# A change to a kernel

A Trainium2 kernel in raw Bass. Each change is traced through the code before it is run; then its result is given, and at the end why.

## The inputs

From the reference program:

~~~python
D_MODEL = 1024
BATCH = 1
SEQ = 256
DEPTH = 1
SSM_GROUP = 16
SSM_STATE = 64
SSM_WIDTH = D_MODEL // 2
SSM_GROUPS = SSM_WIDTH // SSM_GROUP
HEAD_DIM = 64
N_HEADS = D_MODEL // HEAD_DIM
N_KV = N_HEADS // 4
HPG = N_HEADS // N_KV
ATTN_WIDTH = N_HEADS * HEAD_DIM
KV_WIDTH = N_KV * HEAD_DIM
CMP_BLOCK = 32
CMP_STRIDE = 16
CMP_HIDDEN = 4 * HEAD_DIM
SLC_BLOCK = 64
SLC_TOPK = 16
WINDOW = 512
Q_CHUNK = 64
FORCED_SCORE = 1e4
IN_WIDTH = ATTN_WIDTH + 6 * KV_WIDTH + 3 * N_HEADS + SSM_WIDTH + 2 * D_MODEL
N_GROUPS = 4
EXP_PER_GROUP = 8
N_EXPERTS = N_GROUPS * EXP_PER_GROUP
TOPK_IN_GROUP = 2
D_EXPERT = D_MODEL // 4
MOE_BLOCK = 128
EPS = 1e-6
NEG = -1e30
GRID_W = 64
CTX_LEN = 256
NA_HEADS = 8
NA_WIN_R = 8
NA_WIN_C = 16
GQA_HEADS = 8
GQA_KV_HEADS = 2
Q_BLOCK = 128
ROPE_THETA = 10000.0
N_EXPERTS_2 = 32
TOP_K = 4
D_FF = D_MODEL
SWIGLU_LIMIT = 7.0
SWIGLU_ALPHA = 1.702
EXPERT_BLOCK = 128
NORM_EPS = 1e-6
NA_WIDTH = NA_HEADS * HEAD_DIM
IN_COLS = sum(IN_SPLITS)
def setup_inputs(seed=0):
    out = dict(first_inputs(seed))
    for name, value in second_inputs(seed + 1).items():
        if name != "x":
            out[name + "_2"] = value
    return out
def setup_inputs(seed=0):
    import zlib
    import numpy as np
    out = dict(_drawn_inputs(seed))
    spreads = {}
    factors = {'ada_b': 2.86,
     'norm1_g': 8.0,
     'ssm_lam_re': 8.0,
     'ssm_lam_im': 3.211,
     'ssm_log_dt': 3.302,
     'ssm_b_re': 4.525,
     'ssm_b_im': 6.224,
     'ssm_c_re': 5.281,
     'ssm_c_im': 4.282,
     'nsa_cmp_pos': 8.0,
     'norm2_g': 2.701,
     'moe_b_group': 8.0,
     'moe_b_expert': 7.041,
     'g_pre_mix_2': 2.766,
     'g_post_ffn_2': 4.008,
     'rpb_2': 4.691,
     'g_qnorm_2': 4.212,
     'g_knorm_2': 6.384,
     'b_router_2': 3.074,
     'b_gu_2': 8.0,
     'b_dn_2': 8.0}
    for name, (base, spread) in spreads.items():
        noise = np.random.default_rng([zlib.crc32(name.encode()), seed]).standard_normal(out[name].shape)
        drawn = base * np.exp(spread * noise) if base else spread * noise
        out[name] = __import__('jax').numpy.asarray(drawn.astype(out[name].dtype))
    for name, factor in factors.items():
        out[name] = (out[name] * factor).astype(out[name].dtype)
    return out
~~~

## The kernel

This version passes the check below. Parts that the changes do not touch are left out, as marked.

~~~python
from contextlib import ExitStack
import numpy as np
import concourse.bass as bass
from concourse import mybir
F32 = mybir.dt.float32
BF16 = mybir.dt.bfloat16
I32 = mybir.dt.int32
ALU = mybir.AluOpType
ACT = mybir.ActivationFunctionType
AX = mybir.AxisListType
P = 128
T = 256
D = 1024
KD = D // P
TT = T // P
HD = 64
NCMP = 15
EPS = 1e-6
NEG = -1e30
E = 32
# ... lines 21 to 30 left out
def constants():
    p = np.arange(P)
    parts = {}
    parts["ident"] = np.eye(P)
    parts["ones"] = np.ones((P, P))
# ... lines 36 to 60 left out
    at, cols = 0, []
    for name, a in parts.items():
        CONST[name] = (at, a.shape[1])
        at += a.shape[1]
        cols.append(a)
    return np.ascontiguousarray(np.concatenate(cols, 1).astype(np.float32))
# ... lines 67 to 74 left out
def tiles(I):
    dense = np.empty((len(DENSE), P, SLOT), np.float32)
    for i, (name, at, rows, n) in enumerate(DENSE):
# ... lines 78 to 83 left out
def packed(I):
# ... lines 85 to 97 left out
    for n, name in enumerate(("ssm_c_re", "ssm_c_im")):
        c = I[name].reshape(4, P, 64).transpose(1, 0, 2)
        ssm[:, 512 * n:512 * n + 512] = np.concatenate([c, c], 2).reshape(P, 512)
    for n, name in enumerate(("ssm_b_re", "ssm_b_im")):
# ... lines 102 to 110 left out
class Counts:
    def __init__(self, known):
        self.known, self.names, self.values, self.n = known, {}, {}, {}
    def mark(self, sem, key):
        name = self.names[id(sem)]
        assert (name, key) not in self.values, (name, key)
        self.n[name] = self.values[name, key] = self.n.get(name, 0) + 1
        return 1
    def nth(self, sem, key):
        return 1 if self.known is None else self.known[self.names[id(sem)], key]
def program(nc, A, const, ssm, tables, out, known):
    counts = Counts(known)
    mark, nth = counts.mark, counts.nth
    with ExitStack() as ctx:
        def sb(name, shape, dt=F32):
            return ctx.enter_context(nc.sbuf_tensor(name, shape, dt))
        def sem(name):
            return ctx.enter_context(nc.semaphore(name))
# ... lines 129 to 133 left out
        def cst(name, a=None, b=None):
            at, n = CONST[name]
            return K[:, at + (a or 0):at + (n if b is None else b)]
        packs = K[:, NCONST:NCONST + 3 * P].rearrange("p (a b) -> p a b", b=P)
        ring = sb("ring", [P, RING, SLOT])
        xT = sb("xT", [P, KD, T])
        hT = sb("hT", [P, KD, 2 * T])
        hN = sb("hN", [P, TT, D])
        cols = sb("cols", [P, 3, P])
# ... lines 143 to 155 left out
        rstd = sb("rstd", [P, 2 * T])
        rows = rstd[:, T:2 * T]
        ARENA = 16100
        arena = sb("arena", [P, ARENA])
        ps = ctx.enter_context(nc.psum_tensor("ps", [P, 8, 512], F32))
# ... lines 161 to 170 left out
        xtok = hflat[:, 0:TT * D].rearrange("p (t h c) -> p t h c", h=2, c=512)
        grow = hflat[:, 2048:3072].rearrange("p (h c) -> p h c", c=512)
        junk = hflat[:, 3072:4096].rearrange("p (h c) -> p h c", c=512)
        scaled = xT[:, :, :].rearrange("p a b -> p (a b)").rearrange("p (t h c) -> p t h c", h=2, c=512)
# ... lines 175 to 212 left out
        blocks = [[hT[:, 4 * kv + c // 4, T + (c % 4) * 64:T + (c % 4 + 1) * 64] for c in range(16)] for kv in range(2)]
        bd = carve(0, 2, 4 * P)
        cR = carve(1024, 2, 4 * P)
        bR = carve(2048, 2, 256)
        bbuf = carve(2560, 2, 256)
        LA = Lay(s_at)
        Eb = [LA(1024), LA(1024)]
        PT = [LA(1024), LA(1024)]
        sgl = LA(2, 2, T)
        mgd = hN[:, :, :].rearrange("p a b -> p (a b)").rearrange("p (k t) -> p k t", t=T)
        ctxN = hflat[:, 0:TT * D].rearrange("p (a b) -> p a b", b=D)
        yS = LA(4, T)
# ... lines 225 to 230 stand in the diff
        qbT = L2(4, T)
        kbT = L2(2, 2 * T)
        vN = L2(4, 512)
        vbN = L2(4, P)
        o2 = L2(KD, T)
        at2 = L2.at
        E2 = [L2(1024), L2(1024)]
        PT2 = [L2(1024), L2(1024)]
        nab2 = L2(8, T)
        L3 = Lay(at2)
        qbN = L3(TT, 512)
# ... lines 242 to 245 left out
        M = Lay()
# ... lines 247 to 273 left out
        crow = M(4, E)
# ... lines 275 to 278 left out
        def chunk(key, src, *shape):
            chunks.append((key, src, shape))
# ... lines 281 to 291 left out
        for i, (n, c, at) in enumerate(IN1):
# ... lines 293 to 330 left out
        for i, (key, _, _) in enumerate(chunks):
            index[key] = i if i < n1 else front2_at + i - n1
# ... lines 333 to 337 left out
        def weights(eng, key):
            i = index[key]
            eng.wait_ge(full[i % RING], 16 * (i // RING + 1))
            return slot_ap(i, chunks[i if i < n1 else i - front2_at + n1][2])
        def load(sp, key, i, src, shape):
# ... lines 343 to 352 left out
        filled = signal("psum_filled")
        emptied = signal("psum_emptied")
        vemptied = signal("psum_emptied_by_vector")
        madeV = signal("made_by_vector")
        madeA = signal("made_by_scalar")
# ... lines 358 to 377 left out
        block = ctx.enter_context(nc.Block())
        pending = [0]
        def mm(*a, start, stop, **k):
            ins = nc.tensor.matmul(*a, start=start, stop=stop, **k)
            if pending[0] and start and not stop:
                ins.then_inc(freed, pending[0])
                pending[0] = 0
            return ins
        @block.sync
        def _(sp):
            sp.dma_start(K[:, :], const[:, :]).then_inc(const_in, 16)
            for i in range(n1):
                key, src, shape = chunks[i]
                load(sp, key, i, src, shape)
                if key == ("u", 0):
# ... lines 393 to 407 left out
            for i in range(n1, len(chunks)):
                key, src, shape = chunks[i]
                at = index[key]
# ... lines 411 to 416 left out
            def load_moe2(e, wait):
                for j in range(12):
# ... lines 419 to 423 left out
                    else:
                        src = A["w_dn_2"][bass.ds(e, 1), (j - 8) * 256:(j - 7) * 256, :].rearrange("e (k p) c -> p (e k) c", p=P)
                        sp.dma_start(slot_ap(i, (2, D)), src).then_inc(full[i % RING], 16)
# ... lines 427 to 442 left out
        def _(g):
            g.wait_ge(madeA, nth(madeA, "cols"))
            for kv in range(2):
                g.wait_ge(emptied, nth(emptied, ("p1", 6 + kv)))
                for c in range(16):
# ... lines 448 to 450 left out
                    last = nc.gpsimd.tensor_scalar(b[:, 0:60].rearrange("p (g n) -> p g n", n=NCMP), src,
                                                   cols[:, 0, 72 + 16 * kv + c:73 + 16 * kv + c], None, ALU.add)
# ... lines 453 to 476 left out
        def _(pe):
            ident = cst("ident")
            ones = cst("ones")
            def occupy(bank, n, add=False):
                zeros = cst("before", 0, 1).bitcast(BF16)[:, 0:1].broadcast_to([P, 512])
                for _ in range(n):
                    nc.tensor.matmul(ps[:, bank, :], cst("ident", 0, 64).bitcast(BF16), zeros, start=not add, stop=not add,
                                     skip_group_check=True)
# ... lines 485 to 489 left out
            last.then_inc(filled, mark(filled, "cols"))
# ... lines 491 to 495 left out
            def sumsq(key, bank, sq, n=T):
                pe.wait_ge(madeA, nth(madeA, ("sq", key)))
                for k in range(KD):
                    last = mm(ps[:, bank, 0:n], ones, sq[:, k, :], start=k == 0, stop=k == KD - 1)
                last.then_inc(filled, mark(filled, ("ss", key)))
# ... lines 501 to 749 left out
            def router(n, c):
# ... lines 751 to 756 left out
                pe.wait_ge(madeA, nth(madeA, ("sq", n, c)))
# ... lines 758 to 811 left out
            for c in range(4):
                b = 2 * ((c + 1) % 2)
                if c >= 2:
                    pe.wait_ge(madeV, nth(madeV, ("mgd", c - 2)))
# ... lines 816 to 831 left out
            pe.wait_ge(madeV, nth(madeV, ("mgd", 2)))
            for c in range(4):
                w = weights(pe, ("wo", c))
                for m in range(2):
                    for k in range(KD):
                        if c == 0 and m == 0 and k == 6:
                            pe.wait_ge(madeV, nth(madeV, ("mgd", 3)))
# ... lines 839 to 845 left out
            def moe_front(n):
                router_turn(n)
                for j, bank in enumerate((0, 2, 3, 4)):
                    tt, q = j // 2, j % 2
                    for k in range(4):
                        last = transpose(ps[:, bank, k * P:(k + 1) * P], xT[:, 4 * q + k, tt * P:(tt + 1) * P])
                last.then_inc(filled, mark(filled, ("hN", n)))
                if n == 2:
                    for k in range(KD):
                        last = mm(ps[:, 5 + k // 4, (k % 4) * P:(k % 4 + 1) * P], gain[:, 0, k:k + 1].broadcast_to([P, P]), ident,
# ... lines 856 to 859 left out
                occupy(7, 13 if n == 1 else 3)
                pe.wait_ge(madeV, nth(madeV, ("chosen", n)))
                for tt in range(TT):
                    mm(ps[:, 1, 256 + tt * E:256 + (tt + 1) * E], cst("before"), Am[:, tt, :], start=True, stop=tt == 0)
                    if tt == 1:
                        mm(ps[:, 1, 256 + E:256 + 2 * E], ones, Am[:, 0, :], start=False, stop=True)
                for tt in range(TT):
                    last = mm(ps[0:1, 1, 384:384 + E], ones[:, 0:1], Am[:, tt, :], start=tt == 0, stop=tt == 1)
# ... lines 868 to 923 left out
            def down_group(it, u, s):
                w = [group_tile(it, u, 8 + x, (2, D)) for x in range(4)]
# ... lines 926 to 931 left out
            def rows2(e, j):
                i = moe2_at + j
                pe.wait_ge(full[i % RING], e * 16 + 16 * (i // RING + 1))
                return slot_ap(i, (2, D))
            def hidden2(e, u, s, xs):
                for n in range(2):
                    for r in range(2):
                        mm(ps[64 * r:64 * r + 64, 1 + n, :], esel16[u][0:96], bias16[0:96, n * D + r * 512:n * D + (r + 1) * 512],
# ... lines 940 to 961 left out
            def hidden_strips(e, u, s, xs):
                for n in range(2):
                    for x in range(4):
                        mm(ps[32 * x:32 * x + 32, 1 + n, 0:256], esel16[u][0:96, 0:MORE],
                           bias16[0:96, n * D + x * 256:n * D + (x + 1) * 256], start=True, stop=False)
# ... lines 967 to 983 left out
            def moe1():
                s, x = S[1, "first"], S[1, "more"]
                def further(it, u, p, q, b):
                    occupy(7, 6, True)
# ... lines 988 to 990 left out
                    occupy(7, 7, True)
# ... lines 992 to 995 left out
                    occupy(7, 4, True)
# ... lines 997 to 1027 left out
            def moe2():
                s, x = S[2, "first"], S[2, "more"]
                def further(it, u, e, q, b):
                    occupy(7, 9, True)
# ... lines 1032 to 1034 left out
                    occupy(7, 4, True)
                    pe.wait_ge(x["xs"], q + 1)
                    hidden_strips(e, u, x, xsM)
                    occupy(7, 7, True)
# ... lines 1039 to 1070 left out
                occupy(7, 10, True)
                pe.wait_ge(madeV, nth(madeV, ("tables", 2)))
                run_experts(pe, 2, further, first, begin)
                pe.wait_ge(s["ys"], E + 1)
                pe.wait_ge(s["spread"], E + 1)
                scatter(s, ysF, ohtF[1])
            moe_front(1)
            moe1()
            last = mm(ps[:, 0, 0:1], ones, csil[:, 0:1], start=True, stop=True)
            last.then_inc(filled, mark(filled, "moe1"))
            def context_turn(tt, bank):
                for k in range(KD):
                    last = transpose(ps[:, bank + k // 4, (k % 4) * P:(k % 4 + 1) * P], ctxN[:, tt, k * P:(k + 1) * P])
                last.then_inc(filled, mark(filled, ("ctx", tt)))
            pe.wait_ge(madeA, nth(madeA, "ctx rows"))
# ... lines 1086 to 1098 stand in the diff
                if g >= 4:
                    pe.wait_ge(emptied, nth(emptied, ("p2", g - 4)))
                turn2[0] += 1
                return g % 4, g
            def fill2(outs):
                b, g = bank2()
                if g == 1:
                    pe.wait_ge(madeA, nth(madeA, "hctx"))
                for o, lhs, rhs in outs:
                    for k in range(KD):
                        if g == 0 and k % 2 == 0:
                            pe.wait_ge(madeA, nth(madeA, ("h2", k // 2)))
                        last = mm(o(b), lhs(k), rhs(k), start=k == 0, stop=k == KD - 1)
                last.then_inc(filled, mark(filled, ("p2", g)))
            w = weights(pe, ("kvb2", 0))
# ... lines 1114 to 1117 left out
            for c in range(2):
                w = weights(pe, ("qb2", c))
# ... lines 1120 to 1122 left out
            for c in range(2):
                w = weights(pe, ("ka2", c))
# ... lines 1125 to 1127 left out
            for c in range(2):
                w = weights(pe, ("va2", c))
# ... lines 1130 to 1133 left out
            for c in range(2):
                w = weights(pe, ("qa2", c))
# ... lines 1136 to 1154 left out
            def post_squares(c):
                pe.wait_ge(madeA, nth(madeA, ("sq", "post", c)))
                for k in (2 * c, 2 * c + 1):
                    last = mm(ps[:, 0, 0:T], ones, hT[:, k, T:2 * T], start=k == 0, stop=k == KD - 1)
# ... lines 1159 to 1161 left out
            for c in range(4):
# ... lines 1163 to 1165 left out
                if c % 2 == 0:
                    oo = [weights(pe, ("oo" + x, c // 2)) for x in "ab"]
                for n in range(2):
                    for m in range(2):
                        mc = (c % 2) * 2 + m
                        for k in range(4):
                            last = mm(ps[:, b + n, m * T:(m + 1) * T], oo[n][:, k, mc * P:(mc + 1) * P], o2[:, 4 * n + k, :],
# ... lines 1173 to 1176 left out
            for c in range(4):
                w = weights(pe, ("w_o2", c))
                for m in range(2):
                    for k in range(KD):
                        if c == 0 and m == 0 and k == 6:
                            pe.wait_ge(madeV, nth(madeV, ("mgd2", 3)))
                        last = mm(ps[:, 4 + c, m * T:(m + 1) * T], w[:, k, m * P:(m + 1) * P], mgd[:, k, :],
# ... lines 1184 to 1189 left out
            occupy(6, 17)
# ... lines 1191 to 1195 left out
            last = mm(ps[:, 0, 0:1], ones, csil[:, 0:1], start=True, stop=True)
            last.then_inc(filled, mark(filled, "moe2"))
        @block.scalar
        def _(act_):
            a = nc.scalar.activation
            act_.dma_start(hN[:, :, :], A["x"].rearrange("(a p) d -> p a d", p=P)).then_inc(xin, 16)
            def copy(dst, src, scale=1.0):
                return a(dst, src, ACT.Copy, scale=scale)
            def sqrt(key, dst):
                act_.wait_ge(madeV, nth(madeV, ("var", key)))
                a(dst, dst, ACT.Sqrt).then_inc(madeA, mark(madeA, ("std", key)))
            def square(key, src):
                a(hT[:, :, T:2 * T], src, ACT.Square).then_inc(madeA, mark(madeA, ("sq", key)))
# ... lines 1209 to 1214 left out
            act_.wait_ge(filled, nth(filled, "cols"))
            copy(cols[:, :, :].rearrange("p a b -> p (a b)"), ps[:, 0, 0:3 * P])
            act_.drain()
            a(csil[:, :], cols[:, 0, 104:128], ACT.Sigmoid).then_inc(madeA, mark(madeA, "cols"))
            a(small[:, 0, :], cols[:, 2, 32:48], ACT.Exp).then_inc(madeA, mark(madeA, "dt"))
            act_.wait_ge(filled, nth(filled, "x"))
            for tt in range(TT):
                for q in range(2):
                    last = copy(xT[:, 4 * q:4 * q + 4, tt * P:(tt + 1) * P], ps[:, (1, 4)[tt] + q, :].rearrange("p (k t) -> p k t", t=P))
            act_.drain()
            square("n1", xT[:, :, :])
            act_.wait_ge(madeV, nth(madeV, "angle"))
            a(small[:, 4, :], small[:, 1, :], ACT.Exp)
            a(small[:, 5, :], small[:, 3, :], ACT.Sin, scale=SIN2PI)
            a(small[:, 6, :], small[:, 3, :], ACT.Sin, scale=SIN2PI / 2).then_inc(madeA, mark(madeA, "trig"))
            sqrt("n1", rstd[:, 0:T])
# ... lines 1231 to 1253 left out
            for k in range(5, KD):
                last = a(hT[:, k, 0:T], hT[:, k, 0:T], ACT.Identity, scale=gain[:, 0, k:k + 1], bias=mod1[:, k:k + 1])
# ... lines 1256 to 1272 left out
            def sines():
# ... lines 1274 to 1279 left out
                a(tabs[j % 2][:, 1, :], fr[j % 2], ACT.Sin, scale=SIN2PI)
                a(tabs[j % 2][:, 0, :], fr[j % 2], ACT.Sin, scale=SIN2PI / 2)
                act_.drain()
                a(tabs[j % 2][:, 0, :], tabs[j % 2][:, 0, :], ACT.Square).then_inc(madeA, mark(madeA, ("sin", j)))
                nsin[0] += 1
            two = lambda v: v.rearrange("p (a b) -> p a b", a=2)
            for i, (n, c, _) in enumerate(IN1):
# ... lines 1287 to 1339 left out
            def exp(n, i, u):
# ... lines 1341 to 1346 left out
                for s in range(ns):
                    bank, at = (2 * (i % 2) + s // 2, (s % 2) * nk) if n == 1 else (2 * (i % 2) + s, 0)
                    last = a(e_[:, s * nk:s * nk + m], ps[:, bank, at:at + m], ACT.Exp,
                             bias=stat[:, i % 2, s:s + 1], accum_out=stat[:, i % 2, 4 + s:5 + s])
# ... lines 1351 to 1361 left out
            def outs(n, i, u):
# ... lines 1363 to 1368 left out
                else:
# ... lines 1370 to 1374 left out
                    last = copy(o2[:, at:at + 4, tt * P:(tt + 1) * P], ps[:, 6, :].rearrange("p (h t) -> p h t", t=P))
                last.then_inc(emptied, mark(emptied, ("O", n, i)))
            gate_at = [0]
            def gate_products(n):
                for i in range(gate_at[0], gate_at[0] + n):
                    if i % (2 * KD) == 2 * KD - 1:
# ... lines 1381 to 1383 left out
                        dst = mgd[:, 2 * c:2 * c + 2, :] if x == 0 else hT[:, 2 * c:2 * c + 2, T:2 * T]
                        copy(dst, ps[:, 7, :].rearrange("p (m t) -> p m t", t=T)).then_inc(emptied, mark(emptied, ("gate", group)))
                gate_at[0] += n
            def attention(n, units):
# ... lines 1388 to 1390 left out
                for i, u in enumerate(units):
# ... lines 1392 to 1397 left out
            def sigmoids(key):
                act_.drain()
                a(mgd[:, :, :], mgd[:, :, :], ACT.Sigmoid)
                a(hT[:, :, T:2 * T], hT[:, :, T:2 * T], ACT.Sigmoid).then_inc(madeA, mark(madeA, key))
            def moe_front(n):
                for c in range(4):
                    act_.wait_ge(madeV, nth(madeV, ("xf", n, c)))
                    a(hT[:, 2 * c:2 * c + 2, T:2 * T], xT[:, 2 * c:2 * c + 2, :], ACT.Square).then_inc(madeA, mark(madeA, ("sq", n, c)))
                sqrt(n, stok[:, :])
                act_.wait_ge(madeV, nth(madeV, ("r", n)))
                act_.wait_ge(filled, nth(filled, ("hN", n)))
                for j, bank in enumerate((0, 2, 3, 4)):
                    tt, q = j // 2, j % 2
                    last = a(hN[:, tt, q * 512:(q + 1) * 512], ps[:, bank, :], ACT.Identity, scale=rtok[:, tt:tt + 1])
# ... lines 1412 to 1422 left out
            def moe(n):
                s, x = S[n, "first"], S[n, "more"]
                gs, sh = scales[n]
                def half_out(s, half, dst, bank):
                    for k in range(4):
                        d = 4 * half + k
                        last = a(dst[:, d, :], ps[:, bank, k * P:(k + 1) * P], ACT.Identity, scale=gs[:, d:d + 1], bias=sh[:, d:d + 1])
                    last.then_inc(s["xs"], 1)
                def block_of(s, q, onehotT, second=None):
# ... lines 1432 to 1439 left out
                    a(sg[:, 0:w], glu[:, 0:w], ACT.Sigmoid, scale=1.702 if n == 2 else 1.0).then_inc(s["sig"], 1)
# ... lines 1441 to 1463 left out
            last.then_inc(madeA, mark(madeA, "ysig"))
            sigmoids("gates")
            moe_front(1)
            moe(1)
            act_.wait_ge(ctx_in, 16)
            for tt in range(TT):
                a(hflat[:, (2 + tt) * D:(3 + tt) * D], ctxN[:, tt, :], ACT.Square, accum_out=rn[:, tt:tt + 1])
            act_.drain()
            a(rn[:, 4:6], rn[:, 0:2], ACT.Sqrt, scale=1.0 / D, bias=rn[:, 2:3]).then_inc(madeA, mark(madeA, "ctx std"))
            act_.wait_ge(madeV, nth(madeV, "ctx r"))
            for tt in range(TT):
                last = a(ctxN[:, tt, :], ctxN[:, tt, :], ACT.Identity, scale=rn[:, 4 + tt:5 + tt])
# ... lines 1476 to 1502 stand in the diff
                act_.wait_ge(filled, nth(filled, ("p2", g)))
                fn(ps[:, g % 4, :]).then_inc(emptied, mark(emptied, ("p2", g)))
                turn2[0] += 1
            for h in range(2):
                def kv_b(b):
                    copy(kbN[:, 2 * h:2 * h + 2, :], two(b)[:, :, 0:P])
                    return copy(vbN[:, 2 * h:2 * h + 2, :], two(b)[:, :, P:2 * P])
                take2(kv_b)
            for c in range(2):
                take2(lambda b: copy(qbN[:, :, c * 256:(c + 1) * 256], two(b)))
            sqrt("heads", rn[:, 0:24])
            for m in range(4):
# ... lines 1515 to 1530 left out
            for c in range(4):
                act_.wait_ge(filled, nth(filled, ("y2", c)))
                for m in range(2):
                    k = 2 * c + m
                    a(o2[:, k, :], ps[:, 4 + c, m * T:(m + 1) * T], ACT.Identity, scale=gain[:, 4, k:k + 1])
                a(hT[:, 2 * c:2 * c + 2, T:2 * T], two(ps[:, 4 + c, :]), ACT.Square).then_inc(madeA, mark(madeA, ("sq", "post", c)))
            sqrt("post", rstd[:, 0:T])
            moe_front(2)
            moe(2)
            a(rn[:, 22:24], rn[:, 6:8], ACT.Sqrt)
            act_.wait_ge(filled, nth(filled, "moe2"))
            for h in range(2):
                last = a(junk[:, h, :], ps[:, 4 + h, :], ACT.Square, accum_out=rn[:, h:h + 1])
# ... lines 1544 to 1546 left out
            for h in range(2):
                last = a(junk[:, h, :], ps[:, 6 + h, :], ACT.Square, accum_out=rn[:, 2 + h:3 + h])
            last.then_inc(madeA, mark(madeA, ("token squares", 1)))
            sqrt("postf", stok[:, :])
        @block.vector
        def _(v):
            V = nc.vector
            tt_, ts, stt = V.tensor_tensor, V.tensor_scalar, V.scalar_tensor_tensor
# ... lines 1555 to 1558 left out
            def rms(key, bank, dst, n=D):
                v.wait_ge(filled, nth(filled, ("ss", key)))
                ts(dst, ps[:, bank, 0:T], 1.0 / n, EPS, ALU.mult, ALU.add).then_inc(madeV, mark(madeV, ("var", key)))
                v.wait_ge(madeA, nth(madeA, ("std", key)))
                V.reciprocal(dst, dst)
                v.drain()
            def modulate(dst, src, r, gs, sh, key):
                for k in range(KD):
                    last = stt(dst[:, k, :], src[:, k, :], gs[:, k:k + 1], r, ALU.mult, ALU.mult)
                if sh is not None:
                    v.drain()
                    for k in range(KD):
                        last = ts(dst[:, k, :], dst[:, k, :], sh[:, k:k + 1], None, ALU.add)
                last.then_inc(madeV, mark(madeV, key))
            V.memset(cpad, 0.0)
            v.wait_ge(const_in, 16)
            V.tensor_copy(ident16, cst("ident"))
            V.tensor_copy(causal16, cst("causal"))
            V.tensor_copy(cmpmask16, cst("cmpmask"))
            v.wait_ge(madeA, nth(madeA, "cols"))
            tt_(csil[:, :], csil[:, :], cols[:, 0, 104:128], ALU.mult)
            v.drain()
            V.tensor_copy(cpad[:, :, 0:3], csil.rearrange("p (r k) -> p k r", k=KD)).then_inc(madeV, mark(madeV, "csil"))
            lr, li = cols[:, 2, 0:16], cols[:, 2, 16:32]
            sm = lambda i: small[:, i, :]
            v.wait_ge(madeA, nth(madeA, "dt"))
            def step(ins):
                v.drain()
            step(tt_(sm(1), lr, sm(0), ALU.mult))
            step(tt_(sm(2), li, sm(0), ALU.mult))
            step(ts(sm(2), sm(2), 1.0 / TWO_PI, None, ALU.mult))
            step(ts(sm(3), sm(2), MAGIC, None, ALU.add))
            step(ts(sm(3), sm(3), -MAGIC, None, ALU.add))
            tt_(sm(3), sm(2), sm(3), ALU.subtract).then_inc(madeV, mark(madeV, "angle"))
            rms("n1", 6, rstd[:, 0:T])
            tt_(hT[:, :, 0:T], xT[:, :, :], over(rstd[:, 0:T], KD), ALU.mult)
            v.wait_ge(filled, nth(filled, ("mod columns", 0)))
            by_strip = lambda x: x.rearrange("p (m b) -> p m b", b=4)
            tt_(by_strip(mod1[:, 0:16]), ps[:, 2, :].rearrange("p (b m c) -> p m b c", m=4, c=32)[:, :, :, 0],
                by_strip(cols[:, 0, 0:16]), ALU.add).then_inc(vemptied, mark(vemptied, ("mod columns", 0)))
            v.drain()
            stt(gain[:, 0, :], mod1[:, 8:16], 1.0, cols[:, 0, 48:56], ALU.add, ALU.mult).then_inc(madeV, mark(madeV, "gain1"))
            v.drain()
            for k in range(5):
                last = ts(hT[:, k, 0:T], hT[:, k, 0:T], gain[:, 0, k:k + 1], mod1[:, k:k + 1], ALU.mult, ALU.add)
# ... lines 1604 to 1606 left out
            step(ts(sm(7), sm(7), -2.0, 1.0, ALU.mult, ALU.add))
# ... lines 1608 to 1612 left out
            step(ts(sm(8), sm(8), -1.0, None, ALU.add))
            V.reciprocal(sm(10), sm(10))
# ... lines 1615 to 1633 left out
            for n in range(2):
                d_ = bd[:, n, :].rearrange("p (j s h) -> p j s h", s=2, h=16)
                for s in range(2):
                    ts(d_[:, :, s, :], b3(bbuf[:, n, :]), cst("half", s, s + 1), None, ALU.mult)
                c3 = cR[:, n, :].rearrange("p (t c) -> p t c", c=P)
                last = stt(c3, c3, 1.0 if n == 0 else -1.0, over(cst("parity"), 4), ALU.mult, ALU.mult)
            last.then_inc(madeV, mark(madeV, "bd"))
            def fraction(j):
# ... lines 1642 to 1644 left out
                step(ts(f, cst("time", 0, T), th, MAGIC, ALU.mult, ALU.add))
                step(ts(f, f, -MAGIC, None, ALU.add))
                stt(f, cst("time", 0, T), th, f, ALU.mult, ALU.subtract).then_inc(madeV, mark(madeV, ("fr", j)))
            fraction(0)
            fraction(1)
            for j in range(16):
                tb = tabs[j % 2]
                v.wait_ge(madeA, nth(madeA, ("sin", j)))
                step(ts(tb[:, 0, :], tb[:, 0, :], -2.0, 1.0, ALU.mult, ALU.add))
# ... lines 1654 to 1673 left out
            for k in range(4):
                last = stt(yT[:, k, :], uT[:, k, :], cols[:, 2, 48 + k:49 + k], ps[:, 6 + k // 2, (k % 2) * T:(k % 2 + 1) * T],
# ... lines 1676 to 1685 left out
            def maxima(n, i, u):
# ... lines 1687 to 1690 left out
                dst = stat[:, i % 2, 0:ns].rearrange("p (a s) -> p a s", a=2)
                V.tensor_reduce(dst, sc[:, :, :, 0:m], AX.X, ALU.max, negate=True).then_inc(madeV, mark(madeV, ("mx", n, i)))
            def normalise(n, i, u):
                v.wait_ge(madeA, nth(madeA, ("exp", n, i)))
                ns, nk = seg(n, u)
                st = stat[:, i % 2, :]
                c = st[:, 8:8 + ns]
                step(V.reciprocal(c, st[:, 4:4 + ns]))
                if n == 1:
# ... lines 1700 to 1703 left out
                    if x == "cmp":
                        step(ts(c, c, cst("cmprow", tt, tt + 1), None, ALU.mult))
# ... lines 1706 to 1708 left out
            def bias(tt):
                v.wait_ge(bias_in[tt], 256)
                x = nab2[:, :, :].rearrange("p h (r c) -> p (h r) c", c=64)
                tt_(x, x, over(cst("namask"), 32), ALU.add).then_inc(madeV, mark(madeV, ("bias", tt)))
            def attention(n, units):
# ... lines 1714 to 1718 left out
                for i, u in enumerate(units):
# ... lines 1720 to 1726 left out
            tt_(mod1[:, 16:48], mod1[:, 16:48], cols[:, 0, 16:48], ALU.add)
            step(tt_(mod2[:, :, :], mod2[:, :, :], B(cols[:, 1, 0:48], 2), ALU.add))
# ... lines 1729 to 1746 left out
            def merge(key, gkey, out_key):
                v.wait_ge(madeA, nth(madeA, gkey))
                for c in range(4):
                    v.wait_ge(filled, nth(filled, (key, c)))
                    b = 2 * ((c + 1) % 2)
                    for n, x in ((0, mgd[:, 2 * c:2 * c + 2, :]), (1, hT[:, 2 * c:2 * c + 2, T:2 * T])):
                        tt_(x, ps[:, b + n, :].rearrange("p (m t) -> p m t", t=T), x, ALU.mult)
                    v.drain()
                    x = mgd[:, 2 * c:2 * c + 2, :]
# ... lines 1756 to 1758 left out
            stt(gain[:, 1, :], mod1[:, 32:40], 1.0, cols[:, 0, 56:64], ALU.add, ALU.mult)
            stt(gain[:, 2, :], mod2[:, 8:16, 0], 1.0, cols[:, 1, 48:56], ALU.add, ALU.mult)
            stt(gain[:, 3, :], mod2[:, 8:16, 1], 1.0, cols[:, 1, 48:56], ALU.add, ALU.mult)
            tt_(gain[:, 4, :], mod2[:, 16:24, 0], cols[:, 1, 56:64], ALU.mult)
            stt(gain[:, 5, :], mod2[:, 32:40, 0], 1.0, cols[:, 1, 64:72], ALU.add, ALU.mult)
            tt_(gain[:, 0, :], mod2[:, 40:48, 0], cols[:, 1, 72:80], ALU.mult)
            v.drain()
            tt_(wr1, wr1, B(gain[:, 1, :], 36), ALU.mult)
            tt_(gain[:, 2, :], gain[:, 2, :], cols[:, 0, 64:72], ALU.mult)
            V.memset(rn[:, 2:3], EPS)
            merge("branch", "gates", "mgd")
            clear_tables(1)
            for c in range(4):
                v.wait_ge(filled, nth(filled, ("tm", c)))
                for m in range(2):
                    k = 2 * c + m
                    last = stt(xT[:, k, :], ps[:, 4 + c, m * T:(m + 1) * T], mod1[:, 16 + k:17 + k], xT[:, k, :], ALU.mult, ALU.add)
# ... lines 1776 to 1778 left out
            def top_groups():
# ... lines 1780 to 1786 left out
                step(tt_(flat(t2), flat(t2), over(cst("earlier"), TT), ALU.mult))
                step(tt_(x, x, y, ALU.add))
                step(V.tensor_reduce(gx[:, :, 4:8], x, AX.X, ALU.add))
                step(ts(gx[:, :, 4:8], gx[:, :, 4:8], 0.5, NEG, ALU.is_ge, ALU.mult))
# ... lines 1791 to 1793 left out
            def top_experts(kth):
# ... lines 1795 to 1802 left out
                step(V.tensor_tensor_scan(cum, cst("restart"), t2[:, 0:TT * E], 0.0, ALU.mult, ALU.add))
                step(tt_(cum.rearrange("p (t e) -> p t e", e=E), cum.rearrange("p (t e) -> p t e", e=E), each(rt[:, :, 12], E), ALU.add))
                step(stt(t2[:, 0:TT * E], cum, kth + 0.5, t2[:, 0:TT * E], ALU.is_lt, ALU.mult))
                tt_(Am[:, :, :], gt, eq, ALU.add).then_inc(madeV, mark(madeV, ("chosen", 1 if kth == 2 else 2)))
            def moe_front(n):
# ... lines 1808 to 1811 left out
                ts(stok[:, :], ps[:, 1, 96:96 + P + 1:P], 1.0 / D, EPS, ALU.mult, ALU.add).then_inc(madeV, mark(madeV, ("var", n)))
                v.wait_ge(madeA, nth(madeA, ("std", n)))
                V.reciprocal(rtok[:, :], stok[:, :]).then_inc(madeV, mark(madeV, ("r", n)))
                v.drain()
                for tt in range(TT):
                    last = stt((lg if n == 1 else le)[:, tt, 0:nr], ps[:, 1, tt * P:tt * P + nr], rtok[:, tt:tt + 1],
# ... lines 1818 to 1829 left out
                step(stt(sel[:, :, 0:E], places, 1.0, Am[:, :, :], ALU.add, ALU.mult))
            def block_tables(n):
                N = E if n == 2 else E // 4
                cnt = ps[0:1, 1, 384:384 + E]
                c0, c1 = crow[0:1, 0, 0:N], crow[0:1, 1, 0:N]
# ... lines 1835 to 1837 left out
                step(ts(c0, cnt, 1.0 / MORE, (-SLOTS[n] - 0.5) / MORE + 0.5, ALU.mult, ALU.add))
                step(ts(c0, c0, MAGIC, None, ALU.add))
                step(ts(c0, c0, -MAGIC, 0.0, ALU.add, ALU.max))
                step(V.tensor_tensor_scan(c1, cst("ones", 0, N)[0:1], c0, 0.0, ALU.mult, ALU.add))
# ... lines 1842 to 1844 left out
            def shares(n):
# ... lines 1846 to 1852 left out
                step(V.reciprocal(rt[:, :, 10], rt[:, :, 10]))
                step(tt_(Wt[:, :, 0:E], Wt[:, :, 0:E], each(rt[:, :, 10], E), ALU.mult))
            scales = {1: (gain[:, 1, :], mod1[:, 24:32]), 2: (gain[:, 5, :], mod2[:, 24:32, 0])}
            def moe(n):
# ... lines 1857 to 1861 left out
                def gather_onehot(s, dst, g, slots, pair=1):
                    if n == 1:
                        last = tt_(dst.rearrange("p a (x s) -> p a x s", s=SLOTS[1]), of_slots(slots), of_group(sel, g), ALU.is_equal)
                    else:
                        for x in range(pair):
                            for tt in range(TT):
                                m = slots.shape[1]
                                last = ts(dst[:, tt, x * m:(x + 1) * m], slots, sel[:, tt, bass.ds(g + x, 1)], None, ALU.is_equal)
                    last.then_inc(s["gather_onehot"], 1)
                def spread_onehot(s, dst, g, slots):
# ... lines 1872 to 1875 left out
                    else:
                        for tt in range(TT):
                            m = slots.shape[1]
                            for x in range(P // m):
                                e = bass.ds(g, 1)
                                last = ts(dst[:, tt, x * m:(x + 1) * m], slots, sel[:, tt, e], Wt[:, tt, e],
# ... lines 1882 to 1888 left out
                def pair_out(s, dst, half=0, bank=0):
                    for k in range(4):
                        d = 4 * half + k
                        last = ts(dst[:, d, :], ps[:, bank, k * P:(k + 1) * P], gs[:, d:d + 1], sh[:, d:d + 1], ALU.mult, ALU.add)
# ... lines 1893 to 1899 left out
                def select(dst, e):
                    V.tensor_copy(dst[0:96], cst("third")[0:96, bass.ds(e, 1)].broadcast_to([96, SLOTS[2]])).then_inc(selected, 1)
                def units(s, q):
# ... lines 1903 to 1908 left out
                    else:
                        ts(glu[:, 0:w], ps[:, 1, 0:w], 7.0, None, ALU.min).then_inc(s["glu"], 1)
                        ts(lin[:, 0:w], ps[:, 2, 0:w], 7.0, -7.0, ALU.min, ALU.max)
                        v.drain()
                        stt(lin[:, 0:w], lin[:, 0:w], 1.0, glu[:, 0:w], ALU.add, ALU.mult)
# ... lines 1914 to 1916 left out
                slots0 = cst("time", 1, SLOTS[n] + 1)
                def further(it, u, e, q, b):
                    slots = cst("time", 1)[:, bass.ds(b * MORE + (SLOTS[n] - MORE), MORE)]
# ... lines 1920 to 1943 left out
                V.memset(crow[:, 3, 0:1], 0.0).then_inc(s["spread"], 1)
                block_tables(n)
                if n == 2:
                    select(esel16[0], 0)
                    v.wait_ge(s["gathered"], 2)
                    pair_out(s, xsP, 1, 3)
                shares(n)
                spread_onehot(s, ohsF, 0, slots0)
                if n == 1:
                    v.wait_ge(s["gathered"], 1)
                    pair_out(s, xsP, 0, 0)
                gather_onehot(s, ohgF, n, slots0, n)
                run_experts(v, n, further, first)
            moe_front(1)
# ... lines 1958 to 1963 stand in the diff
                    last = stt(xT[:, k, :], ps[:, 4 + k // 2, (k % 2) * T:(k % 2 + 1) * T], mod1[:, 40 + k:41 + k], xT[:, k, :], ALU.mult, ALU.add)
# ... lines 1965 to 1982 stand in the diff
            q3 = lambda x: x.rearrange("p t (h d) -> p (t h) d", d=HD)
            tt_(q3(qt1), q3(qbN), q3(qbN), ALU.mult)
            step(tt_(q3(kt1), q3(kbN), q3(kbN), ALU.mult))
            V.tensor_reduce(rn[:, 0:16], q3(qt1), AX.X, ALU.add)
            step(V.tensor_reduce(rn[:, 16:24], q3(kt1), AX.X, ALU.add))
            ts(rn[:, 0:24], rn[:, 0:24], 1.0 / HD, EPS, ALU.mult, ALU.add).then_inc(madeV, mark(madeV, ("var", "heads")))
            bias(0)
            v.wait_ge(madeA, nth(madeA, ("std", "heads")))
            step(V.reciprocal(rn[:, 0:24], rn[:, 0:24]))
            tt_(q3(qbN), q3(qbN), B(rn[:, 0:16], HD), ALU.mult)
            step(tt_(q3(kbN), q3(kbN), B(rn[:, 16:24], HD), ALU.mult))
            tt_(q3(qbN), q3(qbN), over(gqk[:, 0, :], 16), ALU.mult)
            step(tt_(q3(kbN), q3(kbN), over(gqk[:, 1, :], 8), ALU.mult))
            for x, x1, x2, nh in ((qbN, qt1, qt2, 8), (kbN, kt1, qt2, 2)):
                for tt in range(TT):
                    h3 = lambda y: y[:, tt, 0:nh * HD].rearrange("p (h d) -> p h d", d=HD)
                    h5 = lambda y: y[:, tt, 0:nh * HD].rearrange("p (h a b c) -> p h a b c", a=2, b=2, c=16)
                    tt_(h3(x1), h3(x), over(cst("ropecos", tt * HD, (tt + 1) * HD), nh), ALU.mult)
                    sn = cst("ropesin", tt * HD, (tt + 1) * HD).rearrange("p (a b c) -> p a b c", a=2, b=2)
                    for b in range(2):
                        tt_(h5(x2)[:, :, :, b, :], h5(x)[:, :, :, 1 - b, :],
                            sn[:, None, :, b, :].broadcast_to([P, nh, 2, 16]), ALU.mult)
                    v.drain()
                    step(tt_(h3(x), h3(x1), h3(x2), ALU.add))
# ... lines 2007 to 2019 left out
            rms("post", 0, rstd[:, 0:T])
            for c in range(4):
                y, x = o2[:, 2 * c:2 * c + 2, :], xT[:, 2 * c:2 * c + 2, :]
                step(tt_(y, y, over(rstd[:, 0:T], 2), ALU.mult))
# ... lines 2024 to 2035 left out
            sums = rn[:, 0:4].rearrange("p (t h) -> p t h", h=2)
            step(tt_(stok[:, :], sums[:, :, 0], sums[:, :, 1], ALU.add))
            ts(stok[:, :], stok[:, :], 1.0 / D, EPS, ALU.mult, ALU.add).then_inc(madeV, mark(madeV, ("var", "postf")))
            v.wait_ge(madeA, nth(madeA, ("std", "postf")))
            step(V.reciprocal(rtok[:, :], stok[:, :]))
            for tt in range(TT):
                for h in range(2):
                    stt(scaled[:, tt, h, :], scaled[:, tt, h, :], rtok[:, tt:tt + 1], xtok[:, tt, h, :], ALU.mult,
# ... lines 2044 to 2053 left out
def kernel(**inputs):
# ... lines 2055 to 2066 left out
    for _ in range(2):
# ... lines 2068 to 2071 left out
        out = nc.dram_tensor("out_0_dram", (T, D), F32, kind="ExternalOutput").ap()
        known = program(nc, A, const, ssm, tab, out, known)
    r = _run(nc, [arrays], core_ids=[0])
    return r.results[0]["out_0_dram"].reshape(1, T, D)
~~~

## The check

Each version is built for the chip and then run in the instruction-level simulator with its race detector on. The run must end, and the outputs must be finite and agree with the reference within bounds. A version can fail by a data race, a semaphore race, a deadlock, NaN or inf, wrong values, a read of memory that it has not written, or a refusal by the build. The simulator fills memory that was never written with NaN and refuses most reads of bytes that still belong to an earlier tile. The race detector takes semaphore waits and drains, with what follows from them, as order. Queue order serves between TensorE's matmuls and transposes, except in the row-tile case below; on another engine it does not order a compute instruction's write after an earlier compute instruction's read, whatever the distance. It also counts as data races, when nothing orders them, two engines on one PSUM bank and 32-partition quadrant, reads included; two matmuls from different row tiles of one tiling mode into one bank and quadrant; and two Pool instructions in which different Q7 cores both read or both write the same 16 partitions, the cores being counted from each operand's start partition. A wait on an engine's compute instruction covers its earlier compute instructions. Most reads of SBUF or PSUM bytes last written under another tensor's name are refused, padding included.

## Change 1, to the kernel above

~~~diff
--- before.py
+++ after.py
@@ -225,6 +225,7 @@
         oT = LA(KD, T)
         stat = sb("stat", [P, 2, 16])
         rn = sb("rn", [P, 24])
+        sum_weights = stat[:, :, :].rearrange("p a b -> p (a b)")[:, 0:2 * KD].rearrange("p (k n) -> p k n", n=2)
         L2 = Lay()
         kaT = L2(4, 2 * T)
         qaT = L2(4, T)
@@ -1086,13 +1087,21 @@
             context_turn(0, 2)
             for c in range(4):
                 pe.wait_ge(madeA, nth(madeA, ("sq", "fin", c)))
+                if c == 0:
+                    pe.wait_ge(madeV, nth(madeV, "sum weights"))
                 for k in (2 * c, 2 * c + 1):
-                    for n, sq in enumerate((mgd, o2)):
-                        last = mm(ps[:, n, 0:T], ones, sq[:, k, :], start=k == 0, stop=k == KD - 1)
+                    for tt in range(TT):
+                        last = mm(ps[:, tt, 0:2], mgd[:, k, tt * P:(tt + 1) * P], sum_weights[:, k, :], start=k == 0, stop=k == KD - 1)
                 if c == 1:
                     context_turn(1, 4)
             last.then_inc(filled, mark(filled, ("ss", "fin")))
-            occupy(7, 24)
+            occupy(7, 7)
+            for n, key in enumerate(("r12", "r1")):
+                pe.wait_ge(madeV, nth(madeV, ("diagonal", n)))
+                for tt in range(TT):
+                    j = 2 * n + tt
+                    last = mm(ps[:, 6 + n, tt * P:(tt + 1) * P], ones, rstd[:, j * P:(j + 1) * P], start=True, stop=True)
+                last.then_inc(filled, mark(filled, key))
             turn2 = [0]
             def bank2():
                 g = turn2[0]
@@ -1476,27 +1485,23 @@
             last.then_inc(madeA, mark(madeA, "ctx rows"))
             for c in range(4):
                 act_.wait_ge(madeV, nth(madeV, ("moe1 out", c)))
-                a(mgd[:, 2 * c:2 * c + 2, :], xT[:, 2 * c:2 * c + 2, :], ACT.Square)
-                for k in (2 * c, 2 * c + 1):
-                    last = a(o2[:, k, :], xT[:, k, :], ACT.Square, scale=cols[:, 0, 64 + k:65 + k])
-                last.then_inc(madeA, mark(madeA, ("sq", "fin", c)))
+                a(mgd[:, 2 * c:2 * c + 2, :], xT[:, 2 * c:2 * c + 2, :], ACT.Square).then_inc(madeA, mark(madeA, ("sq", "fin", c)))
             def context_out(tt, bank, ks):
                 for k in ks:
                     last = a(hT[:, k, T + tt * P:T + (tt + 1) * P], ps[:, bank + k // 4, (k % 4) * P:(k % 4 + 1) * P], ACT.Identity,
                              scale=gain[:, 3, k:k + 1], bias=mod2[:, k, 1:2])
                 return last
             act_.wait_ge(filled, nth(filled, ("ctx", 0)))
-            context_out(0, 2, (0, 1, 4, 5, 6, 7))
-            sqrt("fin", rstd[:, 0:T])
-            act_.wait_ge(filled, nth(filled, ("ctx", 1)))
-            context_out(0, 2, (2, 3))
-            context_out(1, 4, range(KD)).then_inc(madeA, mark(madeA, "hctx"))
+            context_out(0, 2, range(4))
+            sqrt("fin", rn[:, 8:12])
+            context_out(0, 2, range(4, KD))
             for c in range(4):
                 act_.wait_ge(madeV, nth(madeV, ("h2 scaled", c)))
                 for k in (2 * c, 2 * c + 1):
                     last = a(hT[:, k, 0:T], hT[:, k, 0:T], ACT.Identity, bias=mod2[:, k, 0:1])
                 last.then_inc(madeA, mark(madeA, ("h2", c)))
-            sqrt("x2", rstd[:, T:2 * T])
+            act_.wait_ge(filled, nth(filled, ("ctx", 1)))
+            context_out(1, 4, range(KD)).then_inc(madeA, mark(madeA, "hctx"))
             turn2 = [0]
             def take2(fn):
                 g = turn2[0]
@@ -1958,6 +1963,8 @@
             moe(1)
             v.wait_ge(madeA, nth(madeA, "ctx std"))
             V.reciprocal(rn[:, 4:6], rn[:, 4:6]).then_inc(madeV, mark(madeV, "ctx r"))
+            V.memset(sum_weights[:, :, 0], 1.0)
+            tt_(sum_weights[:, :, 1], cols[:, 0, 64:72], cols[:, 0, 64:72], ALU.mult).then_inc(madeV, mark(madeV, "sum weights"))
             v.wait_ge(filled, nth(filled, "moe1"))
             for c in range(4):
                 for k in (2 * c, 2 * c + 1):
@@ -1965,18 +1972,24 @@
                 last.then_inc(madeV, mark(madeV, ("moe1 out", c)))
             V.memset(crow[:, 3, 2:3], 0.0).then_inc(madeV, mark(madeV, ("shift", 2)))
             v.wait_ge(filled, nth(filled, ("ss", "fin")))
-            r12, r1 = rstd[:, 0:T], rstd[:, T:2 * T]
-            step(ts(r12, ps[:, 0, 0:T], EPS / D, EPS * EPS, ALU.mult, ALU.add))
-            stt(r12, ps[:, 1, 0:T], 1.0 / D, r12, ALU.mult, ALU.add).then_inc(madeV, mark(madeV, ("var", "fin")))
-            ts(r1, ps[:, 0, 0:T], 1.0 / D, EPS, ALU.mult, ALU.add).then_inc(madeV, mark(madeV, ("var", "x2")))
+            var12, var1 = rn[:, 8:10], rn[:, 10:12]
+            step(ts(var12, ps[:, 0:2, 0], EPS / D, EPS * EPS, ALU.mult, ALU.add))
+            ts(var1, ps[:, 0:2, 0], 1.0 / D, EPS, ALU.mult, ALU.add)
+            step(stt(var12, ps[:, 0:2, 1], 1.0 / D, var12, ALU.mult, ALU.add))
+            V.memset(crow[:, 3, 3:4], 0.0).then_inc(madeV, mark(madeV, ("var", "fin")))
             v.wait_ge(madeA, nth(madeA, ("std", "fin")))
-            step(V.reciprocal(r12, r12))
+            step(V.reciprocal(rn[:, 8:12], rn[:, 8:12]))
+            for n in range(2):
+                for j in (2 * n, 2 * n + 1):
+                    last = ts(rstd[:, j * P:(j + 1) * P], cst("ident"), rn[:, 8 + j:9 + j], None, ALU.mult)
+                last.then_inc(madeV, mark(madeV, ("diagonal", n)))
+            v.wait_ge(filled, nth(filled, "r12"))
+            r12, r1 = ps[:, 6, 0:T], ps[:, 7, 0:T]
             for c in range(4):
                 for k in (2 * c, 2 * c + 1):
                     last = stt(hT[:, k, 0:T], xT[:, k, :], gain[:, 2, k:k + 1], r12, ALU.mult, ALU.mult)
                 last.then_inc(madeV, mark(madeV, ("h2 scaled", c)))
-            v.wait_ge(madeA, nth(madeA, ("std", "x2")))
-            step(V.reciprocal(r1, r1))
+            v.wait_ge(filled, nth(filled, "r1"))
             for k in range(KD):
                 stt(xT[:, k, :], xT[:, k, :], cols[:, 0, 64 + k:65 + k], r1, ALU.mult, ALU.mult)
             v.wait_ge(emptied, nth(emptied, ("p2", 3)))
~~~

### Trace

1. The hunks in order.
 - Declarations: `sum_weights` is a [P, 8, 2] view of the first 16 of 32 fp32 columns of `stat`.
 - PE: the sums become token-major in `ps[:, tt, 0:2]`, banks 0 and 1, with `mgd` as the stationary operand and a wait on "sum weights". `occupy(7, 24)` becomes `occupy(7, 7)`. Four matmuls of `ones` with `rstd` diagonals go to banks 6 and 7, marks "r12" and "r1".
 - ACT: the scaled squares into `o2` go. `context_out` for tile 0 changes from k (0,1,4,5,6,7), then (2,3) after ("ctx", 1), to `range(4)`, the sqrt, then `range(4, KD)`. The ("ctx", 1) wait and tile 1 move after the h2 loop. `sqrt("x2")` goes.
 - Vector, first hunk: it writes `sum_weights`.
 - Vector, second hunk: variances go to `rn[:, 8:12]`, diagonals to `rstd`, and r12 and r1 are read from banks 6 and 7.

2. Are the `sum_weights` bytes free and complete? Vector's memset fills column 0 and `tt_` fills column 1, which is 8 elements each and disjoint. The mark sits on the later instruction, and PE waits on it at c == 0. The earlier users of `stat` are the attention units, whose exp results Vector has awaited in `normalise`. The next writer is `maxima` of attention 2, on Vector after its ("ss", "fin") wait. This closes.

3. Are the sum matmuls right? `lhsT` is `mgd[:, k, tt*128:(tt+1)*128]`, [128, 128], and the moving operand is [128, 2]. Partition m of bank tt receives sum x² in column 0 and sum x²·g² in column 1 for token tt*128+m. For tt = 0 the group starts at k = 0 and stops at k = 7; tt = 1 runs interleaved in another bank, so neither start clears the other's bits. `pending` is consumed at the first start-and-not-stop matmul, as before.

4. Vector arithmetic. `ps[:, 0:2, 0]` is [P, 2] with a step of one bank. `var12` is drained before the stt reads it, and that stt has one PSUM tensor and one SBUF tensor. The stt is drained too, and the `crow` memset carries ("var", "fin"). Whether a DMA could be touching the `crow` bytes depends on left-out layout and sync lines. ACT takes the sqrt of four columns, and Vector reciprocates and drains. Diagonal j uses `rn[:, 8+j]`: j = 0, 1 for r12 and j = 2, 3 for r1. A `ones` matmul sums over partitions, so each output column n holds r[n] on all partitions. The values agree with the old formula.

5. Banks 6 and 7. The moe1 results there were read by Vector before ("moe1 out", 3), which ACT awaits before ("sq", "fin", 3), which PE awaits before `occupy(7, 7)`. Two start=True writes at disjoint columns of one bank clear bits but not data. Vector reads bank 6 while PE writes bank 7, so those are different banks.
 Can PE reuse bank 7 while Vector still reads r1? The printed p2 turns use banks 0 to 3. ACT's `sqrt("heads", ...)` waits on a Vector mark later than the r1 reads and precedes its evacuations from g = 4 on. PE at g = 8 waits for ("p2", 4), which orders the later phases behind those reads, given that the left-out loops reach g = 8. The shapes of kaT, vN and qaT suggest they do.

6. Moved "hctx". It now follows the h2 marks, so a wait on h2 no longer implies it. `fill2` has `if g == 1: pe.wait_ge(madeA, nth(madeA, "hctx"))`, and g = 0 is the h = 0 half (`kbN[:, 0:2]`, the sequence's own tokens). Banks 2 to 5 are therefore not overwritten early by g = 2 or later.

7. Where does `context_out(0, 2, range(4))` write, and who still reads there? It writes `hT[:, k, T + tt*P : ...]`. `ctxN` is `hflat[:, 0:TT * D]`. The definition of `hflat` is left out, but its slices run to 4096 columns (`junk` is 3072:4096). `hT` is [P, 8, 512], exactly 4096 columns. `hN` and `xT` have only 2048. So `hflat` reads as `hT` flattened, and the old split order, with k = 2 and 3 kept back until ("ctx", 1), fits only that.
 Under that layout `ctxN[:, 1, :]` is flat 1024 to 2047, which is `hT` k = 2 and 3 over all 512 columns. Tile 0 at k = 2 writes flat 1024+256 to 1024+383, which is 1280 to 1407. At k = 3 it writes 1792 to 1919. Both ranges lie inside `ctxN[:, 1, :]`. At k = 0 and 1 the writes fall in `ctxN[:, 0, :]`, which ("ctx", 0) shows as consumed. The tail k = 4 to 7 is beyond `ctxN`.

8. Is the write at k = 2, 3 ordered after the PE reads? The PE order is `context_turn(0, 2)` with mark ("ctx", 0), sums c = 0, sums c = 1, then `context_turn(1, 4)`, which transposes `ctxN[:, 1, k*P:...]` for k = 0 to 7 and marks ("ctx", 1).
 The ACT order is squares c = 0 to 3, wait ("ctx", 0), then `context_out(0, 2, range(4))`. The squares wait only on Vector's ("moe1 out", c), which depends on "moe1" and is earlier on PE. Nothing on ACT before the write waits for `context_turn(1, 4)`. The first wait that would cover it is inside `sqrt("fin", ...)`: Vector's ("var", "fin") follows ("ss", "fin"), which follows that turn in PE order. It comes after `range(4)`, one call too late. So the second half, `range(4, KD)`, is protected but needs no protection.

9. The old code called `context_out(0, 2, (2, 3))` after the ("ctx", 1) wait, and the removed block took that wait with it. Vector's `hT[:, k, 0:T]` writes also touch `ctxN` tile 1, but they follow the ("ss", "fin") wait and are ordered. Only ACT's writes at k = 2, 3 are exposed. The new PE wait on "sum weights" also sits before the second turn.

10. Weighing. Arithmetic, operands, banks 6 and 7, and "hctx" hold on the printed lines. The overlap of `hT` k = 2, 3 with `ctxN` tile 1 is a write after an unordered read by PE, present on every schedule because no wait chain connects the two. The race detector reports it even if the timing happens to give right values. The one inference is that `hflat` is `hT`, supported by its size and by the former order. The forecast is a data race between ACT's context write and PE's context transpose.

Verdict before the run: it fails with a data race (chance of passing: 5 in 100).

### Result

The version failed with a data race.

~~~text
RaceCondition: Single-core race (core 0)
WRITE(hT) without proper synchronization with prior op READ(hT) which is PE instruction #2457, but this WRITE is only synchronized with PE instructions through #2446.
Prior Instruction I-2905 :  PE Matmult out=[dt.float32@ps_set+2304:[[4096, 128], [1, 128]]] in=[dt.float32@consts_set:[[1876, 128], [1, 128]], dt.float32@hT_set+1280:[[4096, 128], [1, 128]]] start_tensor_calc=True stop_tensor_calc=True is_transpose=True tile_size=(128, 128) tile_position=(0, 0) 
Current Instruction I-5219 : ACT Activation out=[dt.float32@hT_set+1280:[[4096, 128], [1, 128]]] in=[dt.float32@ps_set+1280:[[4096, 128], [1, 128]], dt.float32@mod2_set+5:[[96, 128], [1, 1]], dt.float32@gain_set+26:[[48, 128], [1, 1]], 0] func=ActivationFunctionType.Identity 
~~~

## Trying a fix

Step 8 found this fault. The ACT Identity writing `hT_set+1280` is k = 2 of `context_out(0, 2, range(4))`; PE #2457, its reader, is a transpose of the second turn, beyond #2446. A repair must put k = 2, 3 after `sqrt("fin", ...)`, whose wait covers that turn.

~~~diff
--- before.py
+++ after.py
@@ -1493,7 +1493,7 @@
                 return last
             act_.wait_ge(filled, nth(filled, ("ctx", 0)))
-            context_out(0, 2, range(4))
+            context_out(0, 2, (0, 1, 4, 5))
             sqrt("fin", rn[:, 8:12])
-            context_out(0, 2, range(4, KD))
+            context_out(0, 2, (2, 3, 6, 7))
             for c in range(4):
                 act_.wait_ge(madeV, nth(madeV, ("h2 scaled", c)))
~~~

The writes at k = 2 and 3 now follow the ("var", "fin") wait, which follows ("ss", "fin") and so `context_turn(1, 4)`. The early writes touch only consumed tile 0 and bytes beyond `ctxN`. All eight k are still written once, and no wait or mark is added, so no cycle arises. The remaining risk is a hidden second race, most likely on bank 7 between the r1 reads and left-out PE lines. Chance of passing: 88 in 100.

The patched version passed the check.

The run confirms that the message is gone and no second fault shows in the check; the patched version was not run on a chip. The patch cures the fault: `sqrt("fin", rn[:, 8:12])` holds k = 2, 3 behind the second turn through ("ss", "fin"). It adds no wait. It gives up only the place of k = 2, 3 before that wait, and k = 4, 5 take it. The place after `sqrt("fin", ...)` is not the only repair, as the try's "must" suggests: a wait on ("ctx", 1) ahead of the writes at k = 2, 3, as the code had before the change, would order them too.

## Why change 1 failed

The deciding rule comes from the message and from the Trainium skill's architecture overview: engines run independently and only semaphores order them, so ACT's write over bytes that PE reads needs a wait chain from that read. Before the change, `act_.wait_ge(filled, nth(filled, ("ctx", 1)))` stood ahead of `context_out(0, 2, (2, 3))` and gave it. A chip could transpose overwritten context rows, so harm is possible there (not run).

The trace in hindsight. The forecast was right, by the true cause. Steps 7 and 8 decided it, and both hold. Step 7 inferred that `hflat` is `hT` because its definition is left out; the message settles the overlap by naming `hT_set+1280` for both accesses. Step 5 rested partly on left-out p2 loops and step 4 on left-out `crow` lines. The patched version keeps the diagonals, the r12 and r1 reads from banks 6 and 7, and the `crow` mark, so those doubts close for the check. It also keeps "hctx" after the h2 marks, as step 6 accepted. The wait that step 8 called one call too late is the one the patched version relies on.

To carry over. When a reordering moves writes ahead of a semaphore wait, work out the flat ranges of every view of the destination buffer and confirm that, for the bytes the moved writes touch, an earlier wait still covers the other engines' earlier reads and writes.
